# A change to a kernel

A Trainium2 kernel in Tile. Each change is traced through the code before it is run; then its result is given, and at the end why.

## The inputs

From the reference program:

~~~python
D_MODEL = 1024
BATCH = 1
SEQ = 256
DEPTH = 2
N_HEADS = 16
HEAD_DIM = D_MODEL // N_HEADS
CONV_WIDTH = 31
D_FF = ((8 * D_MODEL // 3) + 127) // 128 * 128
N_EXPERTS = 8
TOP_K = 2
Q_BLOCK = 128
EPS = 1e-6
N_A_LAYERS = (DEPTH + 1) // 2
N_B_LAYERS = DEPTH - N_A_LAYERS
N_DENSE = (DEPTH + 1) // 2
N_MOE = DEPTH // 2
FORGET_BIAS_MEAN = 2.0
N_MIXERS = 2
N_POOL_LAYERS = (DEPTH + 1) // 2
N_ATTN_LAYERS = DEPTH // 2
POOL_WINDOWS = (2, 4, 8, 16)
N_POOL_GROUPS = len(POOL_WINDOWS)
POOL_GC = D_MODEL // N_POOL_GROUPS
HEAD_DIM_2 = 64
N_HEADS_2 = D_MODEL // HEAD_DIM_2
N_KV_HEADS = 4
N_GROUPS = N_HEADS_2 // N_KV_HEADS
WINDOW = 128
BLOCK = 128
QKV_DIM = (N_HEADS_2 + 2 * N_KV_HEADS) * HEAD_DIM_2
D_FF_2 = 2816
CONV_W = 3
RMS_EPS = 1e-6
_drawn_inputs = setup_inputs
def setup_inputs(seed=0):
    out = dict(first_inputs(seed))
    for name, value in second_inputs(seed + 1).items():
        if name != "x":
            out[name + "_2"] = value
    return out
def setup_inputs(seed=0):
    import zlib
    import numpy as np
    out = dict(_drawn_inputs(seed))
    spreads = {}
    factors = {'pool_b_2': 2.817, 'attn_b_qkv_2': 4.136, 'ffn_conv_b_2': 3.291}
    for name, (base, spread) in spreads.items():
        noise = np.random.default_rng([zlib.crc32(name.encode()), seed]).standard_normal(out[name].shape)
        drawn = base * np.exp(spread * noise) if base else spread * noise
        out[name] = jnp.asarray(drawn.astype(out[name].dtype))
    for name, factor in factors.items():
        out[name] = (out[name] * factor).astype(out[name].dtype)
    return out
~~~

## The kernel

This version passes the check below. Parts that the changes do not touch are left out, as marked.

~~~python
import numpy as np
import concourse.bass as bass
import concourse.tile as tile
from concourse import mybir
F32 = mybir.dt.float32
F32R = mybir.dt.float32r
I32 = mybir.dt.int32
AF = mybir.ActivationFunctionType
ALU = mybir.AluOpType
AX = mybir.AxisListType
PSUM = bass.MemoryType.PSUM
P = 128
S = 256
D = 1024
NT = D // P
FF = 2816
NP_FF = FF // 256
EPS = 1e-6
NEG = -1.0e30
NE = 8
EXP_UNITS = 33
TAPS = 31
HEAD_SCALE = 0.125
PE_TAPS = (8, 8, 8, 14)
RAW_BUFS = 5
HL_BUFS = 3
VECS = ["gm0", "gf0", "gkv", "gm1", "gf1", "gfin", "hm0", "hf0", "hm1", "hf1", "hfin"]
CONST_A = [(n, 8) for n in VECS] + [
    ("cbin", 16), ("cwdw", 8 * TAPS), ("cbdw", 8), ("lng", 8), ("lnb", 8), ("cbo", 8),
    ("ident", 128), ("one", 128)]
# ... lines 31 to 37 stand in the diff
        off[name] = (n, w)
        n += w
    return off, n
OFF_A, NA = offsets(CONST_A)
OFF_B, NB = offsets(CONST_B)
QPERM = [h for i in range(4) for h in (i, 4 + i)] + [h for i in range(4) for h in (8 + i, 12 + i)]
ATT1 = "q0 q1 s0 v00 v01 t0 s1 p0 q2 v10 t1 s2 p1 v11 q3 o0 t2 s3 p2 o1 o2:0123 t3 o2:45+ p3 o2:67+ o3".split()
ATT2 = "q0 q1 s0 v q2 t0 s1 p0 q3 t1 s2 p1 o0 t2 s3 p2 o1 o2:0123 t3 o2:45+ p3 o2:67+ o3".split()
def unit_plan():
    u = []
    for p in range(4):
        u.append(("conv", "col", "conv_w_in", 1024 + 256 * p))
        u.append(("conv", "col", "conv_w_in", 256 * p))
    for p in range(4):
        u.append(("conv", "row", "conv_w_out", 256 * p))
    def ffn(ph, gate, up, g0, u0, down):
        for p in range(NP_FF):
            u.append((ph, "col", gate, g0 + 256 * p))
            u.append((ph, "col", up, u0 + 256 * p))
            if p > 1:
                u.append((ph, "row", down, 256 * (p - 2)))
        for p in (NP_FF - 2, NP_FF - 1):
            u.append((ph, "row", down, 256 * p))
    ffn("ffn", "gate", "up", 0, 0, "down")
    for p in range(4):
        u.append(("att", "col", "w_kvf", 256 * p))
    for what in ATT1:
        if what[0] == "q":
            u.append(("att", "col", "w_q", 256 * int(what[1])))
        elif what[0] == "v":
            u.append(("att", "half", "w_kvf", (4 * int(what[2]), 1024 + 512 * int(what[1]))))
        elif what[0] == "o" and what[-1] != "+":
            u.append(("att", "row", "w_o", 256 * int(what[1])))
    for e in range(NE):
        for c in range(5):
            for w in ("mgate", "mup"):
                for k0 in (0, 4):
                    u.append(("moe", "half", (w, e), (k0, 512 * c)))
            for r in range(2):
                u.append(("moe", "row", ("mdown", e), 512 * c + 256 * r))
        u.append(("moe", "col", ("mgate", e), 2560))
        u.append(("moe", "col", ("mup", e), 2560))
        u.append(("moe", "row", ("mdown", e), 2560))
    u.append(("pool", "pool", "pool", 0))
    ffn("ffa", "in0", "in0", FF, 0, "out0")
    u.append(("at2", "col", "qkv", 1024))
    for what in ATT2:
        if what[0] == "q":
            u.append(("at2", "colq", "qkv", int(what[1])))
        elif what[0] == "v":
            u.append(("at2", "col", "qkv", 1280))
        elif what[0] == "o" and what[-1] != "+":
            u.append(("at2", "rowq", "o2", int(what[1])))
    ffn("ffb", "in1", "in1", FF, 0, "out1")
    return u
PLAN = unit_plan()
# ... lines 94 to 107 left out
def consumption(phases):
    order = []
    base = {}
    for i, (ph, *_r) in enumerate(PLAN):
        base.setdefault(ph, i)
    for ph in ("conv", "ffn", "att", "moe", "pool", "ffa", "at2", "ffb"):
        if ph not in phases:
            continue
        idx = [i for i, r in enumerate(PLAN) if r[0] == ph]
        if ph == "moe":
            order += [base["moe"] + k for k in moe_order()]
        elif ph == "pool":
# ... lines 120 to 123 left out
def pack_weights(I):
    src = {
        "conv_w_in": I["conv_w_in"][0], "conv_w_out": I["conv_w_out"][0],
        "gate": I["ffn_w_gate"][0], "up": I["ffn_w_up"][0], "down": I["ffn_w_down"][0],
        "w_kvf": I["w_kvf"], "w_q": I["w_q"][0], "w_o": I["w_o"][0],
        "in0": I["ffn_w_in_2"][0], "out0": I["ffn_w_out_2"][0],
        "in1": I["ffn_w_in_2"][1], "out1": I["ffn_w_out_2"][1],
        "qkv": I["attn_w_qkv_2"][0], "o2": I["attn_w_o_2"][0],
    }
    for e in range(NE):
        src["mgate", e] = I["moe_w_gate"][0, e]
        src["mup", e] = I["moe_w_up"][0, e]
        src["mdown", e] = I["moe_w_down"][0, e]
    ws = np.empty((len(PLAN), P, 2048), np.float32)
    cols = np.concatenate([np.arange(64 * h, 64 * h + 64) for h in QPERM])
    for i, (_ph, kind, name, a) in enumerate(PLAN):
        dst = ws[i]
        if kind == "pool":
            w = I["pool_w_2"][0]
            dst.reshape(P, 4, 2, 256)[...] = w.reshape(4, 2, P, 256).transpose(2, 0, 1, 3)
            continue
        w = src[name]
        if kind == "col":
            dst.reshape(P, 8, 256)[...] = w[:, a:a + 256].reshape(8, P, 256).transpose(1, 0, 2)
        elif kind == "colq":
            n = 256 * a
            dst.reshape(P, 8, 256)[...] = w[:, cols[n:n + 256]].reshape(8, P, 256).transpose(1, 0, 2)
        elif kind == "half":
            k0, n0 = a
            dst.reshape(P, 4, 512)[...] = \
                w[k0 * P:(k0 + 4) * P, n0:n0 + 512].reshape(4, P, 512).transpose(1, 0, 2)
        elif kind == "row":
            dst.reshape(P, 2, 1024)[...] = w[a:a + 256].reshape(2, P, 1024).transpose(1, 0, 2)
        elif kind == "rowq":
# ... lines 158 to 172 stand in the diff
           "triu": (r[:, None] <= r[None, :]), "strict": (r[:, None] < r[None, :]),
           "cmask": np.where(r[None, :] <= r[:, None], 0.0, NEG),
           "iota": np.broadcast_to(r[None, :], (P, P))}
    q = r[:, None]
    d0 = q - r[None, :]
    d1 = q + P - np.arange(2 * P)[None, :]
    d = np.concatenate([d0, d1], axis=1)
    out["dist"] = np.where((d >= 0) & (d < P), d, 1.0e32)
    e = np.arange(8)
    out["lt8"] = np.broadcast_to((e[None, :] < e[:, None]).reshape(1, 64), (P, 64))
    return {k: np.ascontiguousarray(v, dtype=np.float32) for k, v in out.items()}
def pack_consts(I):
    def vec(v):
        return np.asarray(v).reshape(-1, P).T
    def rep(v):
        v = np.asarray(v).reshape(1, -1)
        return np.broadcast_to(v, (P, v.shape[1]))
# ... lines 190 to 196 stand in the diff
        "hm0": vec(I["norm_mix_2"][0]), "hf0": vec(I["norm_ffn_2"][0]),
        "hm1": vec(I["norm_mix_2"][1]), "hf1": vec(I["norm_ffn_2"][1]), "hfin": vec(I["norm_f_2"]),
        "cbin": vec(I["conv_b_in"][0]),
        "cwdw": I["conv_w_dw"][0].reshape(TAPS, 8, P).transpose(2, 1, 0).reshape(P, 8 * TAPS),
        "cbdw": vec(I["conv_b_dw"][0]), "lng": vec(I["conv_ln_g"][0]), "lnb": vec(I["conv_ln_b"][0]),
        "cbo": vec(I["conv_b_out"][0]),
        "pb": vec(I["pool_b_2"][0]), "psc": vec(I["pool_scale_2"][0]),
        "bq": vec(bqkv[:1024][perm]), "bk": vec(bqkv[1024:1280]), "bv": rep(bqkv[1280:]),
        "sink": rep(I["attn_sinks_2"][0][QPERM]),
        "bf": np.concatenate([I["b_f"], np.zeros(P - 16, np.float32)])[:, None], "rb": rep(I["router_b"][0]),
        "wf": I["w_kvf"][:, 2048:].reshape(8, P, 16).transpose(1, 0, 2).reshape(P, 128),
        "rw": I["router_w"][0].reshape(8, P, 8).transpose(1, 0, 2).reshape(P, 64),
    })
    for i in range(2):
        c[f"fw{i}"] = I["ffn_conv_w_2"][i].reshape(3, 44, P).transpose(2, 1, 0).reshape(P, 132)
        c[f"fb{i}"] = vec(I["ffn_conv_b_2"][i])
    a = np.concatenate([c[n] for n, _ in CONST_A], axis=1)
    b = np.concatenate([c[n] for n, _ in CONST_B], axis=1)
    return np.ascontiguousarray(a), np.ascontiguousarray(b)
def pack(I):
# ... lines 217 to 225 stand in the diff
        self.rawp, self.hp, self.lp = pools
        self.raw, self.hi, self.lo = {}, {}, {}
        self.nload = self.nh = self.nl = self.pos = 0
    def load(self):
        i = self.nload
        if i >= len(self.order):
# ... lines 232 to 238 stand in the diff
        self.nload += 1
    def fill(self):
        while self.nload < len(self.order) and len(self.raw) < RAW_BUFS:
            self.load()
    def h(self):
        while self.nh < min(len(self.order), self.pos + HL_BUFS + 1):
            i = self.nh
            if i not in self.native:
                if i not in self.raw:
                    break
                self.hi[i] = self.hp.tile([P, 2048], F32R, name="wh")
                self.nc.scalar.activation(out=self.hi[i], in_=self.raw[i], func=AF.Copy)
            self.nh += 1
    def l(self, most=9):
        while most and self.nl < min(self.nh, self.pos + HL_BUFS):
            i = self.nl
            if i not in self.native:
                most -= 1
                t = self.lp.tile([P, 2048], F32R, name="wl")
                self.nc.vector.tensor_tensor(out=t, in0=self.raw.pop(i), in1=self.hi[i].bitcast(F32),
                                             op=ALU.subtract)
# ... lines 260 to 262 left out
    def cur(self, ahead=0):
        i = self.pos + ahead
        return (self.raw[i], None) if i in self.native else (self.hi[i], self.lo[i])
    def adv(self):
        i = self.pos
        if i in self.native:
            self.raw.pop(i)
        else:
            self.hi.pop(i)
            self.lo.pop(i)
# ... lines 273 to 283 left out
class Builder:
    def __init__(self, tc, A, phases, dump, ctx):
# ... lines 286 to 288 left out
        self.cp = ep(tc.tile_pool(name="consts", bufs=1))
        self.rawp = ep(tc.tile_pool(name="rawp", bufs=RAW_BUFS))
# ... lines 291 to 293 left out
        self.wk = ep(tc.tile_pool(name="wk", bufs=2))
        self.sm = ep(tc.tile_pool(name="sm", bufs=3))
        self.dram = ep(tc.tile_pool(name="dram", bufs=1, space=bass.MemoryType.DRAM))
        self.ps = ep(tc.tile_pool(name="ps", bufs=4, space=PSUM))
        ep(tc.manual_schedule())
        self.x = self.cp.tile([P, NT, S], F32, name="x")
        self.ca = self.cp.tile([P, NA], F32, name="ca")
        self.cb = self.cp.tile([P, NB], F32, name="cb")
# ... lines 302 to 306 left out
        self.st = Stream(nc, (self.rawp, self.hp, self.lp), A["ws"], A["band"], order, native)
        self.st.fill()
        nc.sync.dma_start(out=self.cb, in_=A["cb"])
        self.ident = self.c("ident")
        self.one = self.c("one")
# ... lines 312 to 317 left out
    def c(self, name, i=0, n=None):
        if name in OFF_A:
            t, (o, w) = self.ca, OFF_A[name]
        else:
            t, (o, w) = self.cb, OFF_B[name]
        if n is None:
            return t[:, o:o + w]
        return t[:, o + i:o + i + n]
    def big(self, dt, name):
        return self.b8.tile([P, 2048], dt, name=name, tag="b8")
    def bank(self, tag, dt=F32):
        return self.ps.tile([P, 512], dt, name="ps_" + tag, tag=tag)
    def mm(self, out, lhsT, rhs, start, stop):
        self.nc.tensor.matmul(out, lhsT, rhs, start=start, stop=stop, skip_group_check=True)
    def mm3(self, out, lh, ll, rh, rl, start, stop):
        self.mm(out, lh, rh, start, False)
        self.mm(out, lh, rl, False, False)
        self.mm(out, ll, rh, False, stop)
    def unit_B(self, tag, xs):
        H, L = self.st.cur()
        ps = self.bank(tag)
# ... lines 339 to 350 left out
    def unit_down(self, acc, acts, first, last, tiles=range(NT)):
        units = [self.st.cur(i) for i in range(len(acts))]
        for j in tiles:
            o = acc[j // 2][:, (j % 2) * S:(j % 2 + 1) * S]
            for i, (xh, xl) in enumerate(acts):
                H, L = units[i]
                for m in range(2):
                    w = slice(m * 1024 + j * P, m * 1024 + j * P + P)
                    a = slice(m * S, (m + 1) * S)
                    self.mm3(o, H[:, w], L[:, w], xh[:, a], xl[:, a],
                             first and i == 0 and m == 0 and j % 2 == 0, last and i == len(acts) - 1 and m == 1)
    def parts(self):
        t = self.wk.tile([P, 1024], F32R, name="parts", tag="y4", bufs=4)
        return t[:, 0:512], t[:, 512:1024]
    def split(self, src, h, l):
        self.nc.scalar.activation(out=h, in_=src, func=AF.Copy)
        self.nc.vector.tensor_tensor(out=l, in0=src, in1=h.bitcast(F32), op=ALU.subtract)
# ... lines 368 to 371 left out
    def sum_mm(self, ps, col, sq, b, first, last):
        for jj in range(2):
            for t in range(2):
                self.mm(ps[:, col + 2 * t:col + 2 * t + 2],
                        sq[:, jj * S + t * P:jj * S + t * P + P], self.one[:, 0:2],
                        first and b == 0 and jj == 0 and t == 0, last and b == 3 and jj == 1 and t == 1)
    def sums_pe(self, tiles):
        ps = self.bank("g")
# ... lines 380 to 382 left out
    def sums(self, total):
        ps = self.bank("g")
        for t in range(2):
            self.mm(ps[:, 2 * t:2 * t + 2], total[:, t * P:t * P + P], self.one[:, 0:2], True, True)
        return ps[:, 0:4:2]
    def plus(self, t, u):
        self.nc.vector.tensor_tensor(out=t, in0=t, in1=u, op=ALU.add)
# ... lines 390 to 396 left out
    def rstd(self, ss):
        v = self.sm.tile([P, 2], F32, name="v")
        self.nc.vector.tensor_scalar(v, ss, 1.0 / D, EPS, op0=ALU.mult, op1=ALU.add)
        return self.rsqrt(v)
    def stats(self, total):
        return self.rstd(self.sums(total))
    def rsqrt(self, v, n=2):
        nc = self.nc
        yi = self.sm.tile([P, n], I32, name="yi", tag="yi%d" % n)
        nc.vector.tensor_scalar(yi, v.bitcast(I32), 1, None, op0=ALU.logical_shift_right)
        y = self.sm.tile([P, n], F32, name="y0", tag="y0%d" % n)
        nc.vector.tensor_scalar(y.bitcast(I32), yi, -1, 0x5F3759DF, op0=ALU.mult, op1=ALU.add)
        for _ in range(3):
            a = self.sm.tile([P, n], F32, name="na", tag="na%d" % n)
            nc.vector.tensor_tensor(out=a, in0=y, in1=y, op=ALU.mult)
            b = self.sm.tile([P, n], F32, name="nb", tag="nb%d" % n)
            nc.vector.scalar_tensor_tensor(b, a, -0.5, v, op0=ALU.mult, op1=ALU.mult)
            y2 = self.sm.tile([P, n], F32, name="ny", tag="ny%d" % n)
# ... lines 415 to 422 stand in the diff
        self.nc.scalar.activation(out=rb, in_=ps[:, :S], func=AF.Copy)
        return rb
    def rb2(self, rb):
        return rb[:, None, :].to_broadcast([P, 2, S])
    def v2(self, t):
        return t.rearrange("p (a s) -> p a s", a=2)
    def square(self, b):
        sq = self.wk.tile([P, 512], F32, name="sq", tag="w1", bufs=4)
        self.nc.scalar.activation(out=sq, in_=self.x2(b), func=AF.Square)
        return sq
    def gained_h(self, b, gain, xs):
        for j in (2 * b, 2 * b + 1):
            self.nc.scalar.activation(out=xs[0][:, j * S:(j + 1) * S], in_=self.x[:, j, :], func=AF.Copy,
                                      scale=self.c(gain, j, 1))
    def gained_l(self, b, gain, xs):
        for j in (2 * b, 2 * b + 1):
            w = slice(j * S, (j + 1) * S)
            self.nc.vector.scalar_tensor_tensor(xs[1][:, w], self.x[:, j, :], self.c(gain, j, 1),
                                                xs[0][:, w].bitcast(F32), op0=ALU.mult, op1=ALU.subtract)
    def added(self, acc, bias=None):
        def upd(b):
            if bias is None:
                self.nc.vector.tensor_tensor(out=self.x2(b), in0=self.x2(b), in1=acc[b], op=ALU.add)
                return
            for j in (2 * b, 2 * b + 1):
                self.nc.vector.scalar_tensor_tensor(
                    self.x[:, j, :], acc[b][:, (j % 2) * S:(j % 2 + 1) * S],
                    self.c(bias, j, 1), self.x[:, j, :], op0=ALU.add, op1=ALU.add)
        return upd
    def residual(self, upd, gain):
        xs = (self.big(F32R, "xh"), self.big(F32R, "xl")) if gain else None
        sqs = []
        for b in range(4):
# ... lines 456 to 461 left out
            if b > 1:
                self.plus(sqs[0], sqs[b - 1])
            sqs.append(self.square(b))
        if xs:
            self.gained_l(3, gain, xs)
        total = self.fold(self.plus(sqs[0], sqs[3]))
# ... lines 468 to 471 left out
    def conv(self):
        nc, st = self.nc, self.st
        W = TAPS - 1 + S
        xg = self.big(F32, "xg")
        self.table(AF.Sigmoid)
        sqs = [self.square(b) for b in range(4)]
        for b in range(4):
            for j in (2 * b, 2 * b + 1):
                nc.vector.tensor_scalar(xg[:, j * S:(j + 1) * S], self.x[:, j, :], self.c("gm0", j, 1), None,
# ... lines 481 to 487 left out
        def diag(p):
            out = []
            for k0 in range(0, PE_TAPS[p], 8):
                dg = self.big(F32, "dg")
                n = min(8, PE_TAPS[p] - k0)
                for m in range(2):
                    for k in range(n):
                        i = m * n + k
                        nc.scalar.activation(out=dg[:, i * P:(i + 1) * P], in_=self.ident, func=AF.Copy,
                                             scale=self.c("cwdw", (2 * p + m) * TAPS + k0 + k, 1))
# ... lines 498 to 520 left out
        def tap_last(p, up, m):
            k = TAPS - 1
            nc.scalar.activation(out=out(p, m), in_=up[:, m * W + k:m * W + k + S], func=AF.Identity,
                                 scale=self.c("cwdw", (2 * p + m) * TAPS + k, 1), bias=self.c("cbdw", 2 * p + m, 1))
# ... lines 525 to 536 left out
        rb = None
        for p in range(4):
# ... lines 539 to 542 left out
            if p == 0:
# ... lines 544 to 547 left out
                rb = self.bcast(r)
# ... lines 549 to 589 left out
        sqs = []
        for b in range(4):
            nc.vector.tensor_tensor(out=self.v2(self.rows(cc, b)), in0=self.v2(self.rows(cc, b)),
                                    in1=self.rb2(mub), op=ALU.subtract)
            sq = self.wk.tile([P, 512], F32, name="sq", tag="w1", bufs=4)
# ... lines 595 to 597 left out
        rb = self.bcast(r)
        sh, sl = self.big(F32R, "sh"), self.big(F32R, "sl")
        for b in range(4):
            nc.vector.tensor_tensor(out=self.v2(self.rows(cc, b)), in0=self.v2(self.rows(cc, b)),
                                    in1=self.rb2(rb), op=ALU.mult)
            for j in (2 * b, 2 * b + 1):
                o = cc[:, j * S:(j + 1) * S]
                nc.scalar.activation(out=o, in_=o, func=AF.Silu, scale=self.c("lng", j, 1),
                                     bias=self.c("lnb", j, 1))
# ... lines 607 to 612 left out
        acc = self.acc_new()
# ... lines 614 to 616 left out
        self.unit_down(acc, [(self.rows(sh, p), self.rows(sl, p)) for p in (2, 3)], False, True)
# ... lines 618 to 620 left out
    def ffn(self, xs, total, conv=None):
        nc, st = self.nc, self.st
        acc = None
        prev = None
        rb = None
        def scaled(ps, name):
            t = self.wk.tile([P, 512], F32, name=name)
            nc.vector.tensor_tensor(out=self.v2(t), in0=self.v2(ps), in1=self.rb2(rb), op=ALU.mult)
            st.h()
            st.l()
            return t
        def convolved(ps, tile0, name):
# ... lines 633 to 638 left out
            for m in range(2):
                nc.scalar.activation(out=o[:, m * S:(m + 1) * S], in_=up[:, m * W:m * W + S], func=AF.Identity,
                                     scale=self.c(f"fw{conv}", 3 * (tile0 + m), 1),
                                     bias=self.c(f"fb{conv}", tile0 + m, 1))
# ... lines 643 to 657 left out
        for p in range(NP_FF):
# ... lines 659 to 663 left out
            else:
# ... lines 665 to 667 left out
                rb = self.bcast(r)
# ... lines 669 to 674 left out
            if len(pend) == 2:
                if acc is None:
                    acc = self.acc_new()
# ... lines 678 to 687 left out
    def unit_A(self, ps, xs, t, k0, nk, n, first, last):
        H, L = self.st.cur()
# ... lines 690 to 697 left out
        ps = self.bank("g")
# ... lines 699 to 713 left out
        ps = self.bank("g")
# ... lines 715 to 722 left out
        ps = self.bank("g")
# ... lines 724 to 739 left out
    def gates_rows(self, dram, pair):
        t = self.wk.tile([P, 512], F32, name="ck", tag=("us", "sg")[pair % 2])
        src = dram[2 * pair:2 * pair + 2, :].rearrange("h s -> (h s)")[None, :].to_broadcast([P, 512])
# ... lines 743 to 761 left out
    def softmax_exp(self, s, nm, sink):
        nc = self.nc
        d = self.sm.tile([P, 2], F32, name="den", bufs=4)
        for t in range(2):
            w = slice(0, P) if t == 0 else slice(P, 384)
            nc.scalar.activation(out=s[:, w], in_=s[:, w], func=AF.Exp, bias=nm[:, t:t + 1],
                                 accum_out=d[:, t:t + 1])
# ... lines 769 to 785 left out
        ps = self.bank(tag)
# ... lines 787 to 791 left out
        ps = self.bank("g")
# ... lines 793 to 800 left out
    def att1(self, upd):
        nc, st = self.nc, self.st
# ... lines 803 to 813 left out
        for p in range(4):
# ... lines 815 to 820 left out
            if p == 1:
                rb = self.bcast(r)
# ... lines 823 to 838 left out
        def v_unit(c, half):
# ... lines 840 to 844 left out
            if half == 1:
                for t in range(2):
                    nc.scalar.activation(out=v3[:, t, 512 * c:512 * c + 512], in_=vps[c][t], func=AF.Copy,
                                         scale=r[:, t:t + 1])
# ... lines 849 to 877 left out
    def att_core(self, order, q_unit, v_unit, scores, values):
        st = self.st
        q, ss, pts, os, acc = {}, {}, {}, {}, None
        for n, what in enumerate(order):
# ... lines 882 to 908 left out
            else:
                if acc is None:
                    acc = self.acc_new()
# ... lines 912 to 920 left out
    def router(self, upd, gather_start):
        nc = self.nc
        xg = self.big(F32, "xg")
# ... lines 924 to 926 left out
        hps = {}
        sqs = []
# ... lines 929 to 954 left out
        ss = self.sums(total)
# ... lines 956 to 1012 left out
        def gates():
            for t in range(2):
# ... lines 1015 to 1020 left out
                nc.vector.scalar_tensor_tensor(ex, ex, 1.0, sel[:, 8 * t:8 * t + 8], op0=ALU.mult, op1=ALU.mult,
                                               accum_out=d)
# ... lines 1023 to 1026 left out
    def moe(self, upd):
        nc, st = self.nc, self.st
        iota = self.c("iota")
        xg = {}
        def gather_start(p, sel, pos):
            m = self.wk.tile([P, 512], F32R, name="selm", tag="us")
            for t in range(2):
                for i in range(2):
                    e = 8 * t + 2 * p + i
                    nc.vector.tensor_scalar(m[:, t * S + i * P:t * S + i * P + P], iota, pos[:, e:e + 1],
                                            sel[:, e:e + 1], op0=ALU.is_equal, op1=ALU.mult)
            xg[p] = (self.big(F32R, "xgh"), self.big(F32R, "xgl"), m)
        def gather_step(p, b, which=(0, 1)):
            m = xg[p][2]
            for i in which:
                h = (hh, hl)[i]
                ps = self.bank("acc")
                for jj in range(2):
                    j = 2 * b + jj
                    for t in range(2):
                        self.mm(ps[:, jj * S:(jj + 1) * S], h[:, 1024 * t + j * P:1024 * t + j * P + P],
                                m[:, t * S:(t + 1) * S], t == 0, t == 1)
                nc.scalar.activation(out=self.rows(xg[p][i], b), in_=ps, func=AF.Copy)
        def gates_pos(e):
            sg = self.wk.tile([P, S], F32, name="sgt", tag="w1", bufs=4)
            for t in range(2):
                c = 8 * t + e
                nc.vector.tensor_scalar(sg[:, t * P:(t + 1) * P], iota, pos[:, c:c + 1], gate[:, c:c + 1],
                                        op0=ALU.is_equal, op1=ALU.mult)
            return sg
        def gates_T(sg):
            ps = self.bank("acc")
            for t in range(2):
                nc.tensor.transpose(ps[:, t * P:(t + 1) * P], sg[:, t * P:(t + 1) * P], self.ident)
            o = self.wk.tile([P, S], F32, name="sgT", tag="rb")
            nc.scalar.activation(out=o, in_=ps[:, :S], func=AF.Copy)
            return o
        def scatter_step(y, sgT, b):
            ps = self.bank("acc")
            for jj in range(2):
                j = 2 * b + jj
                self.mm(ps[:, jj * S:(jj + 1) * S], y[:, j * P:(j + 1) * P], sgT, True, True)
            nc.vector.tensor_tensor(out=self.x2(b), in0=self.x2(b), in1=ps, op=ALU.add)
# ... lines 1070 to 1072 left out
        def unit_rows(ps, xh, xl, e, n, last_c):
            halves = 1 if last_c else 2
            nk = NT // halves
            for u in range(halves):
                H, L = st.cur()
                for k in range(nk):
                    kk = u * nk + k
                    a = slice(kk * S + (e % 2) * P, kk * S + (e % 2) * P + P)
                    w = slice(k * n, (k + 1) * n)
                    self.mm3(ps[:, :n], xh[:, a], xl[:, a], H[:, w], L[:, w], kk == 0, kk == NT - 1)
                st.adv()
                if u < halves - 1:
                    st.h()
                    st.l()
        hh, hl, sel, gate, pos, gates = self.router(upd, gather_start)
        for i, b in ((0, 0), (0, 1), (1, 0), (1, 1), (0, 2), (0, 3), (1, 2), (1, 3)):
            gather_step(0, b, (i,))
# ... lines 1090 to 1095 stand in the diff
        todo = []
        def down(ah, al, e, c, ahead=True):
            nonlocal yps
            if c == 0:
                yps = [self.bank("acc") for _ in range(2)]
            nm = 4 if c < 5 else 2
            for u in range(nm // 2):
                H, L = st.cur()
                for mm in range(2):
                    m = 2 * u + mm
                    a = slice(m * P, (m + 1) * P)
                    first = c == 0 and m == 0
                    last = c == 5 and m == nm - 1
                    for q in range(2):
                        w = slice(mm * 1024 + q * 512, mm * 1024 + q * 512 + 512)
                        self.mm3(yps[q], ah[:, a], al[:, a], H[:, w], L[:, w], first, last)
# ... lines 1112 to 1115 left out
            if c == 5:
                y = self.wk.tile([P, 1024], F32, name="y", tag="y4", bufs=4)
                for q in range(2):
                    nc.scalar.activation(out=y[:, 512 * q:512 * q + 512], in_=yps[q], func=AF.Copy)
                todo.append((y, sgT[e]))
        def transposed(a, n):
            ps = self.bank("acc")
            for m in range(n // P):
                nc.tensor.transpose(ps[:, m * P:(m + 1) * P], a[:, m * P:(m + 1) * P], self.ident)
            h, l = self.parts()
# ... lines 1126 to 1128 left out
        for i, (e, c) in enumerate(seq):
            n = 512 if c < 5 else 256
            xh, xl, _m = xg[e // 2]
            gps = self.bank("g")
            unit_rows(gps, xh, xl, e, n, c == 5)
            g = self.wk.tile([P, 512], F32, name="gs")
# ... lines 1135 to 1139 left out
            while todo:
                scatter(*todo.pop())
# ... lines 1142 to 1151 left out
            ups = self.bank("g")
# ... lines 1153 to 1167 left out
    def overflow(self, hh, hl, sel, gate, pos):
        nc, tc, ws = self.nc, self.tc, self.A["ws"]
        iota = self.c("iota")
# ... lines 1171 to 1174 left out
        def expert(e):
# ... lines 1176 to 1183 left out
            xg = self.wk.tile([P, 1024], F32, name="xg2", tag="y4", bufs=4)
            for q in range(2):
                ps = self.bank("acc")
                for i in range(4):
                    j = 4 * q + i
                    n = 0
                    for t in range(2):
                        for h in (hh, hl):
                            self.mm(ps[:, i * P:(i + 1) * P], h[:, 1024 * t + j * P:1024 * t + j * P + P],
                                    m[:, t * P:(t + 1) * P], n == 0, n == 3)
                            n += 1
                nc.vector.tensor_copy(out=xg[:, 512 * q:512 * q + 512], in_=ps)
            ps = self.bank("acc")
            for t in range(2):
                nc.tensor.transpose(ps[:, t * P:(t + 1) * P], sg[:, t * P:(t + 1) * P], self.ident)
            sgT = self.wk.tile([P, S], F32, name="sgT", tag="rb")
            nc.vector.tensor_copy(out=sgT, in_=ps[:, :S])
            yps = [self.bank("acc") for _ in range(2)]
            def unit(c, part):
                w = self.big(F32, "ow")
                src = ws[bass.ds(e * EXP_UNITS + (base + 6 * c + part), 1), :, :].rearrange("o p n -> (o p) n")
                nc.sync.dma_start(out=w, in_=src)
                return w
            for c in range(6):
# ... lines 1208 to 1210 left out
                for which in range(2):
                    ps = self.bank("g")
                    for u in range(halves):
                        w = unit(c, which * halves + u)
                        nk = NT // halves
                        for k in range(nk):
                            kk = u * nk + k
                            self.mm(ps[:, :n], xg[:, kk * P:(kk + 1) * P], w[:, k * n:(k + 1) * n],
                                    kk == 0, kk == NT - 1)
                    res.append(ps)
                g = self.wk.tile([P, 512], F32, name="gs")
                nc.scalar.activation(out=g[:, :n], in_=res[0][:, :n], func=AF.Silu)
                nc.vector.tensor_tensor(out=g[:, :n], in0=res[1][:, :n], in1=g[:, :n], op=ALU.mult)
                ps = self.bank("g")
                for k in range(n // P):
                    nc.tensor.transpose(ps[:, k * P:(k + 1) * P], g[:, k * P:(k + 1) * P], self.ident)
                a = self.wk.tile([P, 512], F32, name="sg")
                nc.vector.tensor_copy(out=a[:, :n], in_=ps[:, :n])
                for u in range(n // S):
                    w = unit(c, 2 * halves + u)
                    for k in range(2):
                        for q in range(2):
                            self.mm(yps[q], a[:, (2 * u + k) * P:(2 * u + k + 1) * P],
                                    w[:, k * 1024 + q * 512:k * 1024 + q * 512 + 512],
                                    c == 0 and u == 0 and k == 0, c == 5 and k == 1)
            y = self.wk.tile([P, 1024], F32, name="y", tag="y4", bufs=4)
            for q in range(2):
                nc.vector.tensor_copy(out=y[:, 512 * q:512 * q + 512], in_=yps[q])
            for b in range(4):
                ps = self.bank("g")
                for jj in range(2):
                    j = 2 * b + jj
                    self.mm(ps[:, jj * S:(jj + 1) * S], y[:, j * P:(j + 1) * P], sgT, True, True)
                nc.vector.tensor_tensor(out=self.x2(b), in0=self.x2(b), in1=ps, op=ALU.add)
        most = nc.values_load(ci[0:1, 8:9], min_val=0, max_val=S)
        with tc.If(most > P):
            with tc.For_i(0, NE, 1) as e:
# ... lines 1248 to 1347 stand in the diff
                                               self.c("psc", j, 1), self.x[:, j, :], op0=ALU.mult, op1=ALU.add)
        return upd
    def att2(self, upd):
        nc, st = self.nc, self.st
        xs, total = self.residual(upd, "hm1")
        kt = self.big(F32, "kt")
        v = self.big(F32, "v")
        v3 = v[:, 0:512].rearrange("p (t n) -> p t n", t=2)
        bq8 = self.sm.tile([P, 8], F32, name="bq8", bufs=1)
        nc.vector.tensor_scalar(bq8, self.c("bq"), HEAD_SCALE, None, op0=ALU.mult)
        ps = self.unit_B("g", xs)
        st.adv()
        r = self.stats(total)
        st.l()
        rb = []
        def bcast():
            rb.append(self.bcast(r))
            self.scaled_rows(ps, kt[:, 0:512], rb[0])
            for m in range(2):
                o = kt[:, m * S:(m + 1) * S]
                nc.scalar.activation(out=o, in_=o, func=AF.Identity, bias=self.c("bk", m, 1))
        def v_unit():
            ps = self.bank("g")
            for t in range(2):
                self.unit_A(ps[:, t * S:(t + 1) * S], xs, t, 0, NT, 256, True, True)
            st.adv()
            for t in range(2):
                nc.vector.scalar_tensor_tensor(v3[:, t, :], ps[:, t * S:(t + 1) * S], r[:, t:t + 1], self.c("bv"),
                                               op0=ALU.mult, op1=ALU.add)
        def q_unit(u):
            ps = self.unit_B("g", xs)
            if u == 0:
                bcast()
            st.adv()
            q = self.wk.tile([P, 512], F32, name="gs")
            self.scaled_rows(ps, q, rb[0])
            for m in range(2):
                o = q[:, m * S:(m + 1) * S]
                nc.scalar.activation(out=o, in_=o, func=AF.Identity, bias=bq8[:, 2 * u + m:2 * u + m + 1],
                                     scale=HEAD_SCALE)
            return q
        dist = self.c("dist")
        sinks = self.c("sink")
        def begin(i, ps):
            h = QPERM[i]
            slope = 2.0 ** (-8.0 / 16 * (h + 1))
            s = self.wk.tile([P, 384], F32, name="s", tag="w1", bufs=4)
            nc.vector.scalar_tensor_tensor(s, dist, -slope, ps[:, 0:384], op0=ALU.mult, op1=ALU.add)
            m = self.sm.tile([P, 2], F32, name="mx", bufs=4)
            for t in range(2):
                w = slice(0, P) if t == 0 else slice(P, 384)
                nc.vector.tensor_reduce(out=m[:, t:t + 1], in_=s[:, w], op=ALU.max, axis=AX.X)
            nm = self.sm.tile([P, 2], F32, name="nm", bufs=4)
# ... lines 1401 to 1405 left out
    def final(self, upd):
        nc = self.nc
        _, sqs = self.residual(upd, None)
        rb = self.bcast(self.stats(sqs))
# ... lines 1410 to 1416 left out
    def run(self):
        st, ph = self.st, self.phases
# ... lines 1419 to 1444 left out
def kernel(**inputs):
# ... lines 1446 to 1450 left out
    A = {n: nc.dram_tensor(n, a.shape, mybir.dt.from_np(a.dtype), kind="ExternalInput").ap()
         for n, a in arrays.items()}
    A["out"] = nc.dram_tensor("out", (P, NT, S), F32, kind="ExternalOutput").ap()
# ... lines 1454 to 1458 left out
~~~

## The check

Each version is built for the chip and then run in the instruction-level simulator with its race detector on. The run must end, and the outputs must be finite and agree with the reference within bounds. A version can fail by a data race, a semaphore race, a deadlock, NaN or inf, wrong values, a read of memory that it has not written, or a refusal by the build. The simulator fills memory that was never written with NaN and refuses most reads of bytes that still belong to an earlier tile. Tile gives a tile its slot at its first write; tiles of one tag take their slots in the order in which the code first writes them, while other ready work may be reordered; a deadlock over slots is found when the kernel is built.

## Change 1, to the kernel above

~~~diff
--- before.py
+++ after.py
@@ -31,7 +31,7 @@
 CONST_B = [("pb", 8), ("psc", 8), ("bq", 8), ("bk", 2), ("bv", 256), ("sink", 16),
            ("fw0", 132), ("fb0", 44), ("fw1", 132), ("fb1", 44), ("bf", 1), ("rb", 8),
            ("wf", 128), ("rw", 64), ("triu", 128), ("strict", 128), ("cmask", 128),
-           ("iota", 128), ("dist", 384), ("lt8", 64), ("corner", 30)]
+           ("iota", 128), ("dist", 384), ("lt8", 64)]
 def offsets(layout):
     off, n = {}, 0
     for name, w in layout:
@@ -158,15 +158,15 @@
             n = 256 * a
             dst.reshape(P, 2, 1024)[...] = w[cols[n:n + 256]].reshape(2, P, 1024).transpose(1, 0, 2)
     return ws
+BANDS = (0, 258, 518, 782, 1054)
 def band_constants():
     t = np.arange(S)
-    out, corner = [], []
+    out = []
     for w in (2, 4, 8, 16):
         lag = t[None, :] - t[:, None]
         m = np.where((lag >= 0) & (lag < w), 1.0 / np.minimum(t[None, :] + 1, w), 0.0) - np.eye(S)
-        out += [m[:P, :P], m[P:, P:]]
-        corner.append(m[:P, P:P + w])
-    return [np.ascontiguousarray(np.concatenate(c, axis=1), dtype=np.float32) for c in (out, corner)]
+        out += [m[:P, :P + w], m[P:, P:]]
+    return np.ascontiguousarray(np.concatenate(out, axis=1), dtype=np.float32)
 def shape_constants():
     r = np.arange(P)
     out = {"ident": np.eye(P), "one": np.ones((P, P)),
@@ -190,7 +190,6 @@
     perm = np.concatenate([np.arange(64 * h, 64 * h + 64) for h in QPERM])
     bqkv = I["attn_b_qkv_2"][0]
     c = dict(shape_constants())
-    c["corner"] = band_constants()[1]
     c.update({
         "gm0": vec(I["mix_norm"][0]), "gf0": vec(I["ffn_norm"][0]), "gkv": vec(I["kv_norm"]),
         "gm1": vec(I["mix_norm"][1]), "gf1": vec(I["ffn_norm"][1]), "gfin": vec(I["final_norm"]),
@@ -217,9 +216,7 @@
     I = {k: np.asarray(v) for k, v in I.items()}
     ca, cb = pack_consts(I)
     x = np.ascontiguousarray(I["x"][0].reshape(S, NT, P).transpose(2, 1, 0))
-    gfin = np.broadcast_to(I["final_norm"].reshape(1, D), (P, D))
-    band = np.ascontiguousarray(np.concatenate([band_constants()[0], gfin], axis=1))
-    return {"xt": x, "band": band, "ca": ca, "cb": cb, "ws": pack_weights(I)}
+    return {"xt": x, "band": band_constants(), "ca": ca, "cb": cb, "ws": pack_weights(I)}
 class Stream:
     def __init__(self, nc, pools, ws, band, order, native):
         self.nc, self.ws, self.band, self.order, self.native = nc, ws, band, order, native
@@ -232,7 +229,7 @@
             return
         t = self.rawp.tile([P, 2048], F32, name="raw")
         if self.order[i] < 0:
-            self.nc.sync.dma_start(out=t, in_=self.band)
+            self.nc.sync.dma_start(out=t[:, 0:BANDS[4]], in_=self.band)
         else:
             self.nc.sync.dma_start(out=t, in_=self.ws[self.order[i]])
         self.raw[i] = t
@@ -415,8 +412,8 @@
             nc.vector.scalar_tensor_tensor(y2, b, 1.5, y, op0=ALU.add, op1=ALU.mult)
             y = y2
         return y
-    def bcast(self, r, name="rb"):
-        ps = self.bank("g")
+    def bcast(self, r, name="rb", tag="g"):
+        ps = self.bank(tag)
         for t in range(2):
             self.mm(ps[:, t * P:(t + 1) * P], r[:, t:t + 1].to_broadcast([P, P]), self.ident, True, True)
         rb = self.wk.tile([P, S], F32, name=name, tag="rb")
@@ -1090,6 +1087,7 @@
         st.h()
         st.l()
         gates()
+        self.pool_begin()
         seq = [(e, c) for e in range(NE) for c in range(6)]
         act = None
         yps = None
@@ -1248,100 +1246,87 @@
                 n = nc.values_load(ci[0:1, bass.ds(e, 1)], min_val=0, max_val=S)
                 with tc.If(n > P):
                     expert(e)
+    def pool_begin(self):
+        nc = self.nc
+        self.gg = self.sm.tile([P, 8], F32, name="gg", bufs=1)
+        self.og = self.sm.tile([P, 16], F32, name="og", bufs=1)
+        self.pbs = self.sm.tile([P, 8], F32, name="pbs", bufs=1)
+        nc.vector.tensor_tensor(out=self.gg, in0=self.c("gfin"), in1=self.c("hm0"), op=ALU.mult)
+        nc.vector.tensor_tensor(out=self.pbs, in0=self.c("pb"), in1=self.c("psc"), op=ALU.mult)
+        og = self.og.rearrange("p (j c) -> p j c", c=2)
+        nc.vector.tensor_copy(out=og[:, :, 0], in_=self.one[:, 0:8])
+        nc.vector.tensor_tensor(out=og[:, :, 1], in0=self.c("gfin"), in1=self.c("gfin"), op=ALU.mult)
     def pool(self, upd0):
         nc, st = self.nc, self.st
+        if not hasattr(self, "gg"):
+            self.pool_begin()
         band = st.cur()[0]
-        grow = band[:, 1024:2048]
-        hps = {(t, q): self.bank("g") for q in range(2) for t in range(2)}
-        xg = self.big(F32, "xg")
-        ss = self.sm.tile([P, 8], F32, name="ss")
+        H, L = st.cur(1)
+        xh, xl = self.big(F32R, "xh"), self.big(F32R, "xl")
+        ss = self.bank("acc")
+        zps, sqs = [], []
+        def squares(b):
+            for m in range(2):
+                j = 2 * b + m
+                for t in range(2):
+                    self.mm(ss[:, 2 * t:2 * t + 2], sqs[b][:, m * S + t * P:m * S + t * P + P],
+                            self.og[:, 2 * j:2 * j + 2], j + t == 0, j == NT - 1)
+        def mixed(b):
+            ps = self.bank("g")
+            for t in range(2):
+                for k in range(2):
+                    a = slice((2 * b + k) * S + t * P, (2 * b + k) * S + t * P + P)
+                    w = slice((2 * b + k) * 256, (2 * b + k) * 256 + 256)
+                    self.mm3(ps[:, t * S:(t + 1) * S], xh[:, a], xl[:, a], H[:, w], L[:, w], k == 0, k == 1)
+            zps.append(ps)
         for b in range(4):
             if upd0 is not None:
                 upd0(b)
-            q = b // 2
-            for t in range(2):
-                for j in (2 * b, 2 * b + 1):
-                    nc.tensor.transpose(hps[t, q][:, (j % 4) * P:(j % 4 + 1) * P],
-                                        self.x[:, j, t * P:(t + 1) * P], self.ident)
-            if b % 2 == 0:
-                continue
-            for t in range(2):
-                w = slice(1024 * t + 512 * q, 1024 * t + 512 * q + 512)
-                nc.vector.tensor_tensor(out=xg[:, w], in0=hps[t, q], in1=grow[:, 512 * q:512 * q + 512],
-                                        op=ALU.mult)
-                for k, src in enumerate((hps[t, q], xg[:, w])):
-                    sq = self.wk.tile([P, 512], F32, name="sq", tag="w1", bufs=4)
-                    nc.scalar.activation(out=sq, in_=src, func=AF.Square,
-                                         accum_out=ss[:, 4 * q + 2 * k + t:4 * q + 2 * k + t + 1])
+            sqs.append(self.square(b))
+            for j in (2 * b, 2 * b + 1):
+                w, g = slice(j * S, (j + 1) * S), self.gg[:, j:j + 1]
+                nc.scalar.activation(out=xh[:, w], in_=self.x[:, j, :], func=AF.Copy, scale=g)
+                nc.vector.scalar_tensor_tensor(xl[:, w], self.x[:, j, :], g, xh[:, w].bitcast(F32),
+                                               op0=ALU.mult, op1=ALU.subtract)
+            for j in (2 * b, 2 * b + 1):
+                nc.scalar.activation(out=self.x[:, j, :], in_=self.x[:, j, :], func=AF.Copy,
+                                     scale=self.c("gfin", j, 1))
+            if b:
+                squares(b - 1)
+                mixed(b - 1)
+        squares(3)
         v = self.sm.tile([P, 4], F32, name="vv")
-        nc.vector.tensor_tensor(out=v, in0=ss[:, 0:4], in1=ss[:, 4:8], op=ALU.add)
-        nc.vector.tensor_scalar(v, v, 1.0 / D, None, op0=ALU.mult)
-        nc.vector.tensor_scalar(v[:, 0:2], v[:, 0:2], EPS, None, op0=ALU.add)
+        nc.vector.tensor_scalar(v[:, 0:2], ss[:, 0:4:2], 1.0 / D, EPS, op0=ALU.mult, op1=ALU.add)
+        nc.vector.tensor_scalar(v[:, 2:4], ss[:, 1:4:2], 1.0 / D, None, op0=ALU.mult)
         nc.vector.scalar_tensor_tensor(v[:, 2:4], v[:, 0:2], EPS, v[:, 2:4], op0=ALU.mult, op1=ALU.add)
         r = self.rsqrt(v, 4)
-        H, L = st.cur(1)
-        parts, outs = {}, []
-        def scaled(gi):
-            for t in range(2):
-                o = xg[:, 1024 * t + 256 * gi:1024 * t + 256 * gi + 256]
+        mixed(3)
+        z = self.big(F32, "z")
+        rb1 = self.bcast(r, tag="acc")
+        outs = []
+        for b in range(4):
+            for t in range(2):
+                o, i = z[:, (2 * b + t) * S:(2 * b + t + 1) * S], zps[b][:, t * S:(t + 1) * S]
                 if t:
-                    nc.vector.tensor_scalar(o, o, r[:, 2 + t:3 + t], None, op0=ALU.mult)
+                    nc.vector.tensor_scalar(o, i, r[:, 2 + t:3 + t], None, op0=ALU.mult)
                 else:
-                    nc.scalar.activation(out=o, in_=o, func=AF.Copy, scale=r[:, 2 + t:3 + t])
-        def pooled(gi):
+                    nc.scalar.activation(out=o, in_=i, func=AF.Copy, scale=r[:, 2 + t:3 + t])
             ps = self.bank("acc")
-            c, n = 256 * gi, 2 << gi
-            corner = self.c("corner", n - 2, n)
+            c, n = BANDS[b], P + (2 << b)
             for m in range(2):
-                j = 2 * gi + m
-                o = m * S
-                self.mm(ps[:, o:o + P], xg[:, j * P:(j + 1) * P], band[:, c:c + P], m == 0, True)
-                self.mm(ps[:, o + P:o + S], xg[:, 1024 + j * P:1024 + (j + 1) * P], band[:, c + P:c + S],
-                        False, False)
-                self.mm(ps[:, o + P:o + P + n], xg[:, j * P:(j + 1) * P], corner, False, True)
-            h, l = parts[gi] = self.parts()
-            for m in range(2):
-                w, g = slice(m * S, (m + 1) * S), self.c("hm0", 2 * gi + m, 1)
-                nc.scalar.activation(out=h[:, w], in_=ps[:, w], func=AF.Copy, scale=g)
-            for m in range(2):
-                w, g = slice(m * S, (m + 1) * S), self.c("hm0", 2 * gi + m, 1)
-                nc.vector.scalar_tensor_tensor(l[:, w], ps[:, w], g, h[:, w].bitcast(F32),
-                                               op0=ALU.mult, op1=ALU.subtract)
-        def mixed(gi):
-            ph, pl = parts.pop(gi)
-            ps = self.bank("g")
-            for m in range(2):
-                for k in range(2):
-                    w = slice((2 * gi + k) * 256 + m * P, (2 * gi + k) * 256 + m * P + P)
-                    a = slice(k * S, (k + 1) * S)
-                    self.mm3(ps[:, m * S:(m + 1) * S], H[:, w], L[:, w], ph[:, a], pl[:, a], k == 0, k == 1)
+                f = 2 * b * S + m * P
+                self.mm(ps[:, m * S:m * S + n], z[:, f:f + P], band[:, c:c + n], m == 0, False)
+                self.mm(ps[:, m * S + P:(m + 1) * S], z[:, f + S:f + S + P], band[:, c + n:c + n + P], False, True)
             outs.append(ps)
-        pbs = self.sm.tile([P, 8], F32, name="pbs", bufs=1)
-        for gi in range(4):
-            scaled(gi)
-        pooled(0)
-        rb1 = self.bcast(r)
-        nc.vector.tensor_tensor(out=pbs, in0=self.c("pb"), in1=self.c("psc"), op=ALU.mult)
-        def normed(b):
-            for j in (2 * b, 2 * b + 1):
-                nc.vector.scalar_tensor_tensor(self.x[:, j, :], self.x[:, j, :], self.c("gfin", j, 1), rb1,
-                                               op0=ALU.mult, op1=ALU.mult)
-                nc.scalar.activation(out=self.x[:, j, :], in_=self.x[:, j, :], func=AF.Identity,
-                                     bias=pbs[:, j:j + 1])
-        pooled(1)
-        normed(0)
-        mixed(0)
-        pooled(2)
-        normed(1)
-        mixed(1)
-        pooled(3)
         st.adv()
-        normed(2)
-        mixed(2)
-        normed(3)
-        mixed(3)
         st.adv()
         def upd(b):
+            nc.vector.tensor_tensor(out=self.x[:, 2 * b:2 * b + 2, :], in0=self.x[:, 2 * b:2 * b + 2, :],
+                                    in1=self.rb2(rb1), op=ALU.mult)
+            for m in range(2):
+                j = 2 * b + m
+                nc.scalar.activation(out=self.x[:, j, :], in_=self.x[:, j, :], func=AF.Identity,
+                                     bias=self.pbs[:, j:j + 1])
             for m in range(2):
                 j = 2 * b + m
                 nc.vector.scalar_tensor_tensor(self.x[:, j, :], outs[b][:, m * S:(m + 1) * S],
~~~

### Trace

1. The hunks, in order.
 - `CONST_B` drops `("corner", 30)`, so `NB` shrinks by 30 columns.
 - `BANDS` is new, and `band_constants` returns one array of widened blocks.
 - `pack_consts` drops `corner`; `pack` drops the `gfin` rows from `band`.
 - `Stream.load` writes only `t[:, 0:BANDS[4]]` of a raw slot.
 - `bcast` takes a `tag`.
 - `moe` calls `pool_begin`, which makes `gg`, `og` and `pbs` in `sm` with `bufs=1`.
 - `pool` is rewritten: statistics by matmul into an "acc" bank, mixing before pooling, `z` in a `b8` slot, results in "acc" banks, and the last scaling of `x` moved into `upd`.

2. Band layout. Block widths are P+w+P: 258, 260, 264, 272. The running sums are 0, 258, 518, 782, 1054, equal to `BANDS`. In `pool`, `c, n = BANDS[b], P + (2 << b)` gives n = 130, 132, 136, 144. The second block starts at `c+n` and is 128 wide. For b=3 it ends at 782+144+128 = 1054, the last column the DMA writes. Does anything read columns 1054 to 2047 of that raw tile? The only old reader was `grow = band[:, 1024:2048]`, which is deleted. `native` entries skip the split in `h` and `l`, and `cur` hands out the raw tile. No unwritten column is read in the printed code.

3. Constants. `c["corner"]` and `self.c("corner", ...)` both go, and the list no longer names it. `gfin` and `hm0` are 8 columns wide in `CONST_A`; `pb` and `psc` are 8 wide in `CONST_B`. Space: `cb` goes from 1841 to 1811 words, 120 bytes less. `gg` (32) and `og` (64) add 96 bytes, `pbs` existed already, and `ss` leaves `sm`. SBUF use does not grow.

4. `pool_begin`. `og` is viewed as `p (j c)`, so column 2j gets `one[:, 0:8]` and column 2j+1 gets gfin squared. Together they fill all 16 columns. `gg` and `pbs` are full writes. All five are VectorE operations on SBUF fp32, which is legal. The `hasattr` branch covers a run without `moe`.

5. Are `H, L = st.cur(1)` present at the start of `pool`? Formerly they were fetched after `upd0`. `l` works up to `pos + HL_BUFS`, that is pos+2 inclusive. A call made when pos is one short of the band already covers band+1, provided the raw load has happened, and five raw slots allow it. `adv`'s tail and `moe`'s `upd` are left out; the printed lookahead alone suffices if `l` ran at the last `moe` unit, and nothing printed opposes that.

6. The statistics. `squares(b)` runs as `squares(0)` at b=1, `squares(1)` at b=2, `squares(2)` at b=3, then `squares(3)`. The start flag is `j + t == 0`, true only for the first matmul. For j=0, t=1 the flag is false. By the Trainium skill's PSUM page, a `first_mm` clears the bits of the whole bank, so columns 2:4 are overwritten; j=1 to 7 then add. Columns 0 and 2 hold sum x², columns 1 and 3 sum x²·gfin². The reads `ss[:, 0:4:2]` and `ss[:, 1:4:2]` match. `v[:, 2:4]` becomes EPS·v0 + mean(x²gfin²), the old formula.

7. Does scaling `x` in place spoil its readers? `square(b)`, the `xh` copies and the `xl` subtraction of group b all come earlier in code, and the `gfin` scaling follows. Tile orders the write after those reads. A later `squares(b)` reads `sqs[b]`, a separate "w1" tile; four such tiles fit the four slots.

8. `mixed(b)`. `lhsT` is `xh` (input channel × 128 tokens) and `rhs` is `H[:, w]` (input channel × 256 outputs). With w=(2b+k)·256 this is the packing `transpose(2, 0, 1, 3)`. The output is tokens × 256 at `t*S`. For t=1, k=0 the start flag clears the bits of the whole bank, but t=0 has finished both k by then and its data stays. The old factors gfin and hm0 are both in `gg`; channel mixing and time pooling commute, and the per-token factor `r[:, 2+t]` is applied to `z` before pooling. The algebra is unchanged.

9. `z` and pooling. `z` column (2b+t)·S+m·P gives t=0 at f = 2bS+mP and t=1 at f+S, as the code has. For m=0 the first matmul starts and writes columns 0 to n-1. The second, without start, targets 128 to 255: columns 128 to n-1 have bits set and accumulate, the rest are clear and are overwritten. For m=1 the flag is false, but columns 256 and up were cleared by the m=0 start, so 256 to 256+n-1 are overwritten, and the second adds or overwrites likewise. The largest end is 512, inside one bank. The trip b=3 has the same pattern with n=144.

10. Can the two engines collide in `zps[b]`? ScalarE reads columns 0:256 and VectorE 256:512 of one bank. The skill's PSUM page says such read pairs raise an error if simultaneous. They are accesses to one tile, and Tile serializes any same-bank pair of engines within a tensor. That closes it.

11. Bank slots. "g": `zps` takes exactly four, the fourth in `mixed(3)`; the broadcast now uses "acc", so no fifth "g" is asked for while they are held. "acc": `ss`, the broadcast, then `outs` 0 to 3. `outs[2]` reuses the slot of `ss`, read before `rsqrt`; `outs[3]` reuses the broadcast's, freed by the copy to `rb1`. Could `outs` block the next phase? They are read in `upd(b)`, called by `residual`, while `ffn` takes `acc_new` only once two units pend. Between, `sums` wants "g", free once `z` is written. If `upd0` scatters, its "acc" tile is short-lived and first written beside at most `ss`. No cycle.

12. SBUF slots. `rb1` now lives until `upd`; tag "rb" has two slots, and the next `bcast` follows `residual`. `b8` needs `xh`, `xl`, `z`, then the next pair. The `bufs` of `b8` is left out, but `att2` keeps `xs`, `kt` and `v`, four at once, and after `mixed(3)` `xh` and `xl` are free.

13. `upd`: x·gfin is multiplied by `rb1`, then `pbs` is added, then `outs·psc`. `pool` formerly did the same sum in `normed`. `outs[b]` holds channel tiles 2b and 2b+1 at `m*S`, as the read wants.

14. Weighing. No fault was found. The riskiest new accesses are the flagless m=1 pooling writes, closed by `m == 0` clearing the whole bank, and the earlier `st.cur(1)`, closed by `self.pos + HL_BUFS` as far as printed. The forecast is that this version passes.

Verdict before the run: it passes the check (chance of passing: 87 in 100).

### Result

The version passed the check.

## Why change 1 passed

A near version deadlocked:

~~~text
DeadlockException: Deadlock detected!
Tile raw_11173 (needed by I-11174, InstDMACopy from kernel.py::234) is waiting for a slot of tag 'raw' (without tag= or offset=, a tile's tag is its name) of pool 'rawp' (bufs=5); all of that tag's slots are held by raw_10436, raw_10513, raw_10544, raw_10582, raw_10600.
Tile ps_g_11140 (needed by I-11141, InstMatmult from kernel.py::328) is waiting for a slot of tag 'g' of pool 'ps' (bufs=4); all of that tag's slots are held by ps_g_11025, ps_g_11054, ps_g_11083, ps_g_11126.
If the tiles on a line above must be live at the same time, raise bufs= for their tag or give some of them another tag.
  line 1439, in kernel: with _tile.TileContext(nc) as tc:
~~~

From that version to this one:

~~~diff
--- before.py
+++ after.py
@@ -413,6 +413,6 @@
             y = y2
         return y
-    def bcast(self, r, name="rb"):
-        ps = self.bank("g")
+    def bcast(self, r, name="rb", tag="g"):
+        ps = self.bank(tag)
         for t in range(2):
             self.mm(ps[:, t * P:(t + 1) * P], r[:, t:t + 1].to_broadcast([P, P]), self.ident, True, True)
@@ -1303,5 +1303,5 @@
         mixed(3)
         z = self.big(F32, "z")
-        rb1 = self.bcast(r)
+        rb1 = self.bcast(r, tag="acc")
         outs = []
         for b in range(4):
~~~

The easiest place to break is the broadcast placed between `mixed(3)` and the `z` loop. After `mixed(3)` the four `zps` tiles fill tag "g" (`bufs=4`). Their readers, the copies into `z`, stand after the broadcast in the code. `rb1 = self.bcast(r, tag="acc")` takes its bank from "acc", from which `pool` itself has so far taken only `ss`, whose readers stand before the broadcast in the code.

The near version had `rb1 = self.bcast(r)`, so it asked for a fifth "g". The message says so: `ps_g_11140`, needed by `I-11141`, an `InstMatmult`, waits while `ps_g_11025`, `ps_g_11054`, `ps_g_11083` and `ps_g_11126` hold all four slots. They are very likely `zps`; the message gives only ids. The likely cycle: the matmul needs a `zps` slot back; that needs the ScalarE copy `activation(out=o, in_=i, ...)` for t=0; it follows on ScalarE the broadcast's own copy into `rb1`, which needs the matmul. That ScalarE keeps code order here is inferred from `tc.manual_schedule()`. The wait of `raw_11173` is likely a consequence, as weights are not consumed.

That slots are limited by `bufs` comes from the code and the message; that a slot is freed after its tile's last access, here the last reader, is inferred. The build finds it, so nothing reached a chip.

The trace in hindsight. Step 11 decided it: "so no fifth "g" is asked for while they are held" is exactly the difference from the near version, though it does not trace the ScalarE order behind the cycle, and step 14 ranks other accesses as riskiest.

Step 4 is false in "All five are VectorE operations": `pool_begin` issues four, three `tensor_tensor` and one `tensor_copy`. Step 13 is false in "`pool` formerly did the same sum in `normed`": `normed` held only x·gfin·rb1 and the `pbs` bias; the `outs`·`psc` term already stood in `upd`. The recounted totals hold: 1841 to 1811 columns, 1054 band columns, four "g" tiles.

Steps 5 and 12 rest partly on left-out lines (`adv`, `bufs` of `b8`), and step 11 on the unseen `upd0`. The pass settles those doubts for the build and simulator.

To carry over. When a rewrite keeps PSUM tiles live across a helper that allocates from the same tag, count the live tiles against `bufs` at the helper's first write, and check whether the instructions that free them come after it in the code.
